# A change to a kernel

A Trainium2 kernel in raw Bass. Each change is traced through the code before it is run; then its result is given, and at the end why.

## The inputs

From the reference program:

~~~python
D_MODEL = 1024
BATCH = 1
SEQ = 256
DEPTH = 2
N_MEM = 256
N_A_LAYERS = DEPTH // 2
N_B_LAYERS = DEPTH - N_A_LAYERS
QBLOCK = 128
TOK_HEADS = 12
HEAD_DIM = 64
MEM_HEADS = 4
MEM_HEAD_DIM = 64
TOK_WIDTH = TOK_HEADS * HEAD_DIM
MEM_WIDTH = MEM_HEADS * MEM_HEAD_DIM
MIX_WIDTH = TOK_WIDTH + MEM_WIDTH
MLA_Q_RANK = 256
MLA_KV_RANK = 128
MLA_NOPE = 64
MLA_ROPE = 32
MLA_V = HEAD_DIM
ROPE_THETA = 10000.0
MLA_IN = MLA_Q_RANK + MLA_KV_RANK + MLA_ROPE + MEM_WIDTH
NSA_GROUPS = 2
NSA_HPG = TOK_HEADS // NSA_GROUPS
NSA_BRANCHES = 3
CMP_LEN = 32
CMP_STRIDE = 16
CMP_HIDDEN = 256
SEL_LEN = 64
SEL_TOPK = 16
WINDOW = 512
NSA_IN = TOK_WIDTH + TOK_HEADS * NSA_BRANCHES + MEM_WIDTH
NSA_KV = NSA_BRANCHES * 2 * NSA_GROUPS * HEAD_DIM
D_FF = 2816
DN_ALPHA = (2 * DEPTH) ** 0.25
DN_BETA = (8 * DEPTH) ** -0.25
LN_EPS = 1e-5
RMS_EPS = 1e-6
NEG = -1e30
FORCE_BONUS = 1e4
N_MIXERS = 2
N_A_LAYERS_2 = (DEPTH + N_MIXERS - 1) // N_MIXERS
N_B_LAYERS_2 = DEPTH // N_MIXERS
def setup_inputs(seed=0):
    out = dict(first_inputs(seed))
    for name, value in second_inputs(seed + 1).items():
        if name != "x":
            out[name + "_2"] = value
    return out
def setup_inputs(seed=0):
    import zlib
    import numpy as np
    out = dict(_drawn_inputs(seed))
    spreads = {}
    factors = {'mla_q_norm_g': 8.0,
     'mla_kv_norm_g': 8.0,
     'cmp_pos': 3.388,
     'cmp_b1': 8.0,
     'norm_g_2': 3.07,
     'hg_norm_g_2': 8.0,
     'lru_b_a_2': 50.492,
     'lru_b_x_2': 36.223,
     'final_g_2': 8.694,
     'lru_conv_b_2': 3.328}
    for name, (base, spread) in spreads.items():
        noise = np.random.default_rng([zlib.crc32(name.encode()), seed]).standard_normal(out[name].shape)
        drawn = base * np.exp(spread * noise) if base else spread * noise
        out[name] = __import__('jax').numpy.asarray(drawn.astype(out[name].dtype))
    for name, factor in factors.items():
        out[name] = (out[name] * factor).astype(out[name].dtype)
    return out
~~~

## The kernel

This version passes the check below. Parts that the changes do not touch are left out, as marked.

~~~python
import math
from contextlib import ExitStack
import numpy as np
import concourse.bass as bass
from concourse import mybir
F32 = mybir.dt.float32
U32 = mybir.dt.uint32
BF16 = mybir.dt.bfloat16
R32 = mybir.dt.float32r
ALU = mybir.AluOpType
ACT = mybir.ActivationFunctionType
AXIS = mybir.AxisListType
P = 128
T = 256
DM = 1024
KC = DM // P
TT = T // P
DEPTH = 2
D_FF = 2816
FT = D_FF // P
HEADS, HD = 12, 64
MEM_HEADS = 4
Q_RANK, KV_RANK, ROPE = 256, 128, 32
GROUPS, HPG = 2, 6
CMP_LEN, CMP_STRIDE, CMP_HIDDEN = 32, 16, 256
N_CMP = (T - CMP_LEN) // CMP_STRIDE + 1
# ... lines 27 to 30 left out
PEER_HEADS, NKEYS, TOPK = 8, 128, 16
ALPHA = (2 * DEPTH) ** 0.25
LN_EPS, RMS_EPS = 1e-5, 1e-6
NEG = -1e30
FAR = 1e32
PIECE = 2048
SLOTS = 6
HALF = PIECE // 2
TILE_SLOTS = 6
Q_TILES = 2 * PEER_HEADS
U_TILES = Q_TILES
V_TILES = Q_TILES + NKEYS
LAYER_TILES = Q_TILES + 2 * NKEYS
N_TILES = DEPTH * LAYER_TILES
AHEAD = 3
GROUP = 4
# ... lines 47 to 53 left out
def piece_base(name):
    at = 0
# ... lines 56 to 61 left out
def columns(parts):
    at, where = 0, {}
    for name, n in parts:
        where[name] = at
        at += n
    return where, at
PARAMS, N_PARAMS = columns(
    [("ln_g", 48), ("ln_b", 48), ("q_norm", 2), ("kv_norm", 1), ("cmp_b1", 4), ("cmp_pos", 32),
     ("b_ada", 96), ("norm_g", 32), ("hg_lb", 8), ("hg_norm", 8), ("conv_w", 32),
     ("conv_b", 8), ("b_a", 16), ("b_x", 16), ("lam", 16), ("final_g", 8)])
# ... lines 72 to 78 stand in the diff
ADA_TILES = 12 * KC
ADA_STAGES = 3
ADA_PER_STAGE = ADA_TILES // ADA_STAGES
NORMS = 11
def alibi_slopes(n):
    def pow2(k):
        start = 2.0 ** (-8.0 / k)
        return [start ** (i + 1) for i in range(k)]
    c = 2 ** math.floor(math.log2(n))
    s = pow2(n) if c == n else pow2(c) + pow2(2 * c)[0::2][: n - c]
    return [float(x) for x in np.asarray(s, np.float32)]
class Chain:
    def __init__(self, engine, sem):
        self.engine, self.sem, self.n = engine, sem, 0
    def add(self, instruction):
        instruction.then_inc(self.sem, 1)
        self.n += 1
        return self.n
    def wait(self, n=None):
        self.engine.wait_ge(self.sem, self.n if n is None else n)
def build(nc, stream, tiles_in, keys_in, ada_in, c_in, xT_in, params_in, consts_in, attn_in, masks_in, out):
    ctx = ExitStack()
    with ctx:
        def sb(name, shape, dt=F32):
            return ctx.enter_context(nc.sbuf_tensor(name, shape, dt))
        semaphores = {}
        def S(name):
            if name not in semaphores:
                semaphores[name] = ctx.enter_context(nc.semaphore(name))
            return semaphores[name]
# ... lines 109 to 127 left out
        identity = consts[:, CONSTS["identity"]:CONSTS["identity"] + P]
# ... lines 129 to 133 left out
        def param(name, i):
            at = PARAMS[name] + i
            return params[:, at:at + 1]
# ... lines 137 to 145 left out
        class Place:
            def __init__(self, at, end, memory=arena):
                self.at, self.end, self.memory = at, end, memory
            def take(self, *shape):
                at = self.at
                self.at += math.prod(shape)
                assert self.at <= self.end, (self.at, self.end)
                return carve(at, *shape, memory=self.memory)
# ... lines 154 to 170 left out
        gate_rows_at = dense_at + dense.at
# ... lines 172 to 174 left out
        rows = Place(gate_rows_at, SLOTS * PIECE, ring_words)
        first_rows = rows.take(2, GROUP, NKEYS)
        second_rows = rows.take(2, GROUP, NKEYS)
        late_act = rows.take(2, T)
        a = Place(0, LATE)
# ... lines 180 to 189 stand in the diff
        c_sq = a.take(3, T)
        c_n = a.take(3, T)
        c_std = a.take(2, T)
        rope_t = a.take(4, T)
        qh = a.take(HEADS, T)
        kh = a.take(HEADS, T)
        vh = a.take(TT, HEADS * HD)
        q_mem = a.take(2, T)
# ... lines 198 to 211 stand in the diff
        ada_w = ada.take(2, DM)
        ada_prod = ada.take(2, DM)
# ... lines 214 to 220 stand in the diff
        Y = [ctx.enter_context(nc.psum_tensor(f"gather{i}", [P, 512], F32)) for i in range(4)]
        B = [ctx.enter_context(nc.psum_tensor(f"turn{i}", [P, 512], F32)) for i in range(4)]
        sum_banks = [B[1], B[0], B[2], B[3]]
# ... lines 224 to 228 left out
        def mm(out, lhsT, rhs, start, stop):
            return nc.tensor.matmul(out, lhsT, rhs, start=start, stop=stop, skip_group_check=True)
# ... lines 231 to 249 left out
        def tile_mm(out, t, k, high, low, start, stop):
            cols = slice(k * P, (k + 1) * P)
# ... lines 252 to 257 left out
        def project_pair(q, bank, src, ready=None):
# ... lines 259 to 316 left out
        def heads_filled(n):
            q0 = piece_base("mla_up")
# ... lines 319 to 377 stand in the diff
        hg_kb = hg.take(2 * HG_HEADS, P)
        hg_bf = hg.take(2 * HG_HEADS, P)
# ... lines 380 to 404 left out
        pr.at = BEFORE * T
# ... lines 406 to 420 left out
        def _(pe):
# ... lines 422 to 435 left out
            def ffn(m):
# ... lines 437 to 439 left out
                def half(i, b, turns):
# ... lines 441 to 498 left out
            def mem_kv(m, bank_free):
# ... lines 500 to 508 left out
                for s in range(TT):
                    for k in range(KC):
                        last = mm(B[1][:, s * T:(s + 1) * T], memT[:, k, s * P:(s + 1) * P], w[:, k, :],
                                  k == 0, k == KC - 1)
# ... lines 513 to 555 stand in the diff
                    arrive(pe, q0 + i)
                    project_pair(q0 + i, B[i], xT, normed(0) if i == 0 else None).then_inc(piece_done, 1)
                pe.wait_ge(S("latent_squares"), 1)
                for k in range(2):
                    mm(B[3][:, 0:T], mean_mat, c_sq[:, k, :], k == 0, k == 1)
                mm(B[3][:, T:2 * T], mean_mat, c_sq[:, 2, :], True, True).then_inc(S("latent_sums"), 1)
# ... lines 562 to 596 left out
            def shared_keys():
# ... lines 598 to 609 left out
                pe.wait_ge(S("shared_s"), 2)
                for i in range(4):
# ... lines 612 to 615 left out
                    for r in range(16):
                        last = mm(B[i][:, 0:GROUPS * N_CMP], w[:, r, :], cmp_in[:, i // 2, r, :],
                                  r == 0, r == 15)
                    last.then_inc(piece_done, 1)
                arrive(pe, q0 + 4)
# ... lines 621 to 631 stand in the diff
                q0 = piece_base("nsa_in")
                for i in range(4):
                    arrive(pe, q0 + i)
                    project_pair(q0 + i, B[i], xT, normed(3) if i == 0 else None).then_inc(piece_done, 1)
                arrive(pe, q0 + 4)
                w = slot(q0 + 4, KC, HEADS * 3)
                for s in range(TT):
                    for k in range(KC):
                        last = mm(Y[0][:, s * 64:s * 64 + HEADS * 3], xT[:, k, s * P:(s + 1) * P],
                                  w[:, k, :], k == 0, k == KC - 1)
                last.then_inc(piece_done, 1)
            def hgrn():
# ... lines 644 to 683 left out
                for b4 in range(4):
                    pe.wait_ge(S("hg_far"), b4 + 1)
                    for j in range(4):
                        hc = 4 * b4 + j
                        h, c = hc // 2, hc % 2
                        dst = B[b4][:, j * P:(j + 1) * P]
# ... lines 690 to 737 left out
            def peer(l):
# ... lines 739 to 765 left out
                def gates(j, turns=0):
# ... lines 767 to 773 left out
                def down(n, turns=0, first=False, final=False):
# ... lines 775 to 777 left out
                    for tt in range(TT):
                        hh = expert_high[:, n % 4, tt * P:(tt + 1) * P].bitcast(R32)
                        hl = expert_low[:, n % 4, tt * P:(tt + 1) * P].bitcast(R32)
                        for b in range(2):
                            cols = slice(b * HALF // 2, (b + 1) * HALF // 2)
                            bank = Y[2 * tt + b][:, :]
                            vh = tile_high[:, t % AHEAD, cols].bitcast(R32)
# ... lines 785 to 791 left out
                def turn_sums():
                    for tt in range(TT):
                        for b in range(2):
                            pe.wait_ge(S(("sums_moved_s", "sums_moved_v")[b]), 2 * l + tt + 1)
                            for k in range(4 * b, 4 * b + 4):
                                at = k % 2 * T + tt * P
# ... lines 798 to 845 left out
            attend(0)
            mixer_out(0)
            norm_sums(1)
# ... lines 849 to 855 stand in the diff
            mem_kv(1, lambda i: pe.wait_ge(S("nsa_q_ready"), i + 1))
            pe.wait_ge(S("nsa_q_ready"), 4)
# ... lines 858 to 872 left out
        def _(act):
            def run(out, in_, func, **kw):
                return nc.scalar.activation(out, in_, func, **kw)
            def norm_roots(i):
# ... lines 877 to 886 left out
                run(std, B[1][:, 0:T], ACT.Sqrt, bias=eps[:, (0 if i < 6 else 1):(1 if i < 6 else 2)],
                    scale=1.0).then_inc(S("std_ready"), 1)
            def source_high(stage, src, ready, src_high=src_high):
                for b in range(4):
# ... lines 891 to 893 left out
                    run(src_high[:, sl, :].bitcast(R32), src[:, sl, :], ACT.Copy).then_inc(S("source_high"), 1)
            def weight_high(q, i, b, turns=0):
                if b == 0:
                    arrive(act, q, turns)
                run(w_high[:, 2 * (i % 2) + b, :].bitcast(R32), ring[:, q % SLOTS, b * HALF:(b + 1) * HALF],
                    ACT.Copy).then_inc(S("high_ready"), 1)
            def ffn(m):
                q0 = piece_base(f"ffn{m}")
                def ada_sum(i, turns):
# ... lines 903 to 905 left out
                    run(prod, prod, ACT.Copy, accum_out=mod[:, bass.ds(tile, 1)]).then_inc(S("ada_summed"), 1)
# ... lines 907 to 934 left out
            def mem_evac(m):
                q0 = piece_base(f"mem{m}")
                act.wait_ge(piece_done, q0 + 1)
                run(k_mem[:, :, :], B[0][:, :], ACT.Copy).then_inc(S("mem_ready"), 1)
                act.wait_ge(piece_done, q0 + 3)
                run(v_mem[:, :, :], B[1][:, :], ACT.Copy).then_inc(S("mem_ready"), 1)
            def attend(m):
                us, u0 = UNITS[m], UNIT_BASE[m]
                last = len(us)
                pair = 0
                for n in range(last + 5):
                    if n < last:
# ... lines 947 to 961 stand in the diff
                        pair += 1
                assert pair == PAIRS
            def mla():
                q0 = piece_base("mla_in")
                act.wait_ge(piece_done, q0 + 3)
                run(q_mem[:, :, :], B[2][:, :], ACT.Copy, scale=HD ** -0.5).then_inc(S("q_mem_ready"), 1)
# ... lines 968 to 970 left out
                run(c_std[:, 0, :], B[3][:, 0:T], ACT.Sqrt, bias=eps[:, 1:2], scale=float(DM / Q_RANK))\
# ... lines 972 to 974 left out
                scale = (HD + ROPE) ** -0.5
# ... lines 976 to 983 left out
                for i in range(4):
                    act.wait_ge(*heads_filled(i + 12))
                    run(vh[:, i // 2, i % 2 * 384:(i % 2 + 1) * 384], B[i % 4][:, 0:384], ACT.Copy)\
                        .then_inc(S("heads_s"), 1)
            def shared():
                q0 = piece_base("nsa_kv")
                for i, dst in ((2, ksel), (3, kwin)):
                    act.wait_ge(piece_done, q0 + i + 1)
                    run(dst[:, :, :], B[i][:, :], ACT.Copy).then_inc(S("shared_s"), 1)
                act.wait_ge(piece_done, q0 + 5)
                run(vsw[:, :, :], Y[0][:, :], ACT.Copy).then_inc(S("shared_s"), 1)
# ... lines 995 to 1006 stand in the diff
                    act.wait_ge(piece_done, q0 + i + 1)
                    dst = qh[:, 2 * i:2 * i + 2, :] if i < 3 else q_mem[:, :, :]
                    run(dst, B[i][:, :], ACT.Copy, scale=HD ** -0.5).then_inc(S("nsa_q_ready"), 1)
                act.wait_ge(piece_done, q0 + 5)
                for s in range(TT):
                    run(gate_t[:, s, :], Y[0][:, s * 64:s * 64 + HEADS * 3], ACT.Sigmoid)\
                        .then_inc(S("gates_raw"), 1)
            def hgrn():
                q0 = piece_base("hg_in")
                def take(i):
                    act.wait_ge(piece_done, q0 + i + 1)
                    dst, func = ((hg_bf, ACT.Sigmoid), (hg_bb, ACT.Sigmoid), (hg_q, ACT.Copy))[i // 4]
                    b4 = i % 4
                    run(dst[:, 4 * b4:4 * b4 + 4, :], B[b4][:, :], func).then_inc(S("hg_taken"), 1)
# ... lines 1021 to 1036 left out
                for li in range(8):
# ... lines 1038 to 1042 left out
                    else:
                        run(hg_g[:, 2 * i:2 * i + 2, :], Y[i][:, :], ACT.Silu).then_inc(S("hg_gates"), 1)
# ... lines 1045 to 1048 left out
                run(both[0][:, :, 0, :], both[1][:, :, 0, :], ACT.Exp).then_inc(S("hg_decays"), 1)
                run(both[0][:, :, 1, :], both[2][:, :, 1, :], ACT.Exp).then_inc(S("hg_decays"), 1)
                run(hg_ek[0][:, :, :], hg_ek[0][:, :, :], ACT.Exp).then_inc(S("hg_decays"), 1)
                act.wait_ge(S("hg_level"), 32)
                for b4 in range(4):
                    act.wait_ge(S("hg_level"), 33 + b4)
                    run(hg_far[:, 4 * b4:4 * b4 + 4, :], Y[b4][:, :], ACT.Copy).then_inc(S("hg_far"), 1)
# ... lines 1056 to 1061 left out
                for b4 in range(4):
                    act.wait_ge(S("hg_o_sums"), b4 + 1)
                    run(hg_std[:, 4 * b4:4 * b4 + 4, :], Y[b4][:, :], ACT.Sqrt, bias=eps[:, 1:2],
                        scale=float(DM / P)).then_inc(S("hg_o_std"), 1)
            def lru():
# ... lines 1067 to 1069 left out
                run(sp_t[:, 1, :], sp_t[:, 0, :], ACT.Exp, scale=-1.0).then_inc(S("lam_exp"), 1)
# ... lines 1071 to 1081 left out
                def gates(i):
                    for j in range(4):
# ... lines 1084 to 1088 left out
                        dst = (lru_r, lru_i)[i % 2][i // 2]
                        name = ("b_a", "b_x")[i % 2]
                        for f in range(2):
                            k = 2 * j + f
                            run(dst[:, k, :], B[n % 4][:, f * T:(f + 1) * T], ACT.Sigmoid,
                                bias=param(name, KC * (i // 2) + k), scale=1.0).then_inc(S("lru_taken"), 1)
# ... lines 1095 to 1239 left out
        def _(dve):
# ... lines 1241 to 1268 left out
            def norm_rms(i):
# ... lines 1270 to 1276 left out
                for k in range(KC):
                    chain.wait(first + k // 2 + 1)
# ... lines 1279 to 1287 left out
            def residual(r, ready, banks=Y):
                l, n = r // 2, r % 2
                for k in range(KC):
                    if k % 2 == 0:
                        dve.wait_ge(*ready[k // 2])
                    at = 48 * l + 24 * n + 16 + k
# ... lines 1294 to 1296 left out
            def source_low(stage, src, src_high=src_high, src_low=src_low):
                for b in range(4):
                    dve.wait_ge(S("source_high"), 4 * stage + b + 1)
                    sl = slice(2 * b, 2 * b + 2)
                    V.tensor_tensor(src_low[:, sl, :].bitcast(R32), src[:, sl, :], src_high[:, sl, :],
                                    ALU.subtract).then_inc(S("source_ready"), 1)
            def weight_low(stage, q, i, b, turns=0, loop=6):
                cols = slice(b * HALF, (b + 1) * HALF)
                dve.wait_ge(S("high_ready"), part_base(stage) + 2 * i + b + 1 + 2 * loop * turns)
                V.tensor_tensor(ring_low[:, q % SLOTS, cols].bitcast(R32), ring[:, q % SLOTS, cols],
                                w_high[:, 2 * (i % 2) + b, :], ALU.subtract).then_inc(S("low_ready"), 1)
            def hidden_parts(n4, n, full, high, ready):
# ... lines 1309 to 1311 left out
                V.tensor_tensor(hid_low[:, n4, :].bitcast(R32), hidden[:, n4, :], hid_high[:, n4, :],
                                ALU.subtract).then_inc(S(ready), 1)
# ... lines 1314 to 1341 left out
            def mla():
# ... lines 1343 to 1353 left out
                chain.wait()
                chain.add(V.tensor_tensor(rope_t[r, 2, :], rope_t[r, 0, :], rope_t[r, 1, :], ALU.add))
                chain.wait()
                V.tensor_copy(kh[r, :, :], wide(rope_t[r, 2, :], HEADS)).then_inc(S("rope_key_ready"), 1)
                dve.wait_ge(S("latent_std"), 2)
                chain.add(V.reciprocal(c_std[:, :, :], c_std[:, :, :]))
                chain.wait()
# ... lines 1361 to 1364 left out
                cos, sin = attn_const("rope_q", T)[r, :], attn_const("rope_q", T)[sw, :]
                for i in range(6):
# ... lines 1367 to 1370 left out
                    chain.add(V.tensor_tensor(rope_t[r, 2:4, :], bank[r, :, :], wide(cos, 2), ALU.mult))
                    chain.wait()
                    V.tensor_tensor(qh[r, 2 * i:2 * i + 2, :], rope_t[r, 0:2, :], rope_t[r, 2:4, :],
# ... lines 1374 to 1406 stand in the diff
                    dve.wait_ge(piece_done, q0 + j + 1)
                    bank = B[j][:, :].rearrange("p (a t) -> p a t", t=T)
# ... lines 1409 to 1415 stand in the diff
                        end = 2 * r + CMP_STRIDE * (N_CMP - 1) + 1
                        V.tensor_scalar(cmp_in[:, j, r, :].rearrange("p (g n) -> p g n", n=N_CMP),
                                        z2[:, 2 * j:2 * j + 2, 2 * r:end:CMP_STRIDE],
                                        param("cmp_pos", 16 * j + r), None, ALU.add)\
                            .then_inc(S("blocks_ready"), 1)
            def nsa():
                chain.add(V.memset(probs_c[:, :, :], 0.0))
                dve.wait_ge(S("gates_raw"), 2)
                for s in range(TT):
                    g = gate_t[:, s, 0:3 * HEADS:3]
                    at = ATTN["cmp_valid"] + s
                    last = V.tensor_scalar(g, g, attn[:, at:at + 1], None, ALU.mult)
                last.then_inc(S("gates_ready"), 1)
            def adaptive():
                lb = params[:, PARAMS["hg_lb"]:PARAMS["hg_lb"] + KC]
                V.tensor_tensor(lb_t[:, 0, :], lb, lb, ALU.subtract).then_inc(S("lb_shifted"), 1)
                dve.wait_ge(S("lb_exp"), 1)
                chain.add(V.reciprocal(lb_t[:, 2, :], lb_t[:, 1, :]))
                chain.wait()
                chain.add(V.tensor_tensor(lb_t[:, 3, :], lb_t[:, 1, :], lb_t[:, 2, :], ALU.mult))
                chain.wait()
                chain.add(V.tensor_tensor(lb_t[:, 0, :], lb_t[:, 3, :], lb_t[:, 3, :], ALU.subtract))
                chain.wait()
# ... lines 1439 to 1442 left out
                chain.wait()
                for n in range(4):
                    at = 24 * n + KC
# ... lines 1446 to 1448 left out
                chain.wait()
            def hgrn():
                q0 = piece_base("hg_in")
                def halves(buf):
                    return buf.rearrange("p (h c) t -> p h c t", c=2)
                for d, (f, kf) in enumerate(((hg_bf, hg_kf), (hg_bb, hg_kb))):
# ... lines 1455 to 1461 left out
                    chain.wait()
# ... lines 1463 to 1468 left out
                chain.wait()
                def exponents(li):
                    half = HG_LEVELS[li]
# ... lines 1472 to 1483 left out
                def factors(li):
                    half = HG_LEVELS[li]
# ... lines 1486 to 1491 left out
                def merge(li):
                    for b4 in range(4):
                        dve.wait_ge(S("hg_level"), 4 * li + b4 + 1)
                        dst = hg_near[:, 4 * b4:4 * b4 + 4, :]
                        src = B[b4][:, :].rearrange("p (a t) -> p a t", t=P)
                        if li == 0:
                            ins = V.tensor_copy(dst, src)
                        else:
                            m = masks[:, li * P:(li + 1) * P].bitcast(U32)
                            ins = V.copy_predicated(dst, wide(m, 4), src)
                        ins.then_inc(S("hg_merged"), 1)
# ... lines 1503 to 1627 left out
            def peer(l):
# ... lines 1629 to 1746 left out
                for tt in range(TT):
                    dve.wait_ge(*((S("rows_summed"), 3 * l + 2) if tt == 0 else (tile_done, t0 + LAYER_TILES)))
                    V.tensor_copy(row_sums[:, 2 * tt + 1, :], Y[2 * tt + 1][:, :]).then_inc(S("sums_moved_v"), 1)
# ... lines 1750 to 1822 left out
def constants():
# ... lines 1824 to 1830 left out
    attn = np.zeros((P, N_ATTN), np.float32)
    half = ROPE // 2
    freq = np.float32(10000.0) ** (-np.arange(half, dtype=np.float32) / np.float32(half))
    ang = np.arange(T, dtype=np.float32)[None, :] * freq[:, None]
    cos, sin = np.cos(ang), np.sin(ang)
    for name, scale in (("rope_k", 1.0), ("rope_q", (HD + ROPE) ** -0.5)):
        at = ATTN[name]
        attn[HD:HD + ROPE, at:at + T] = np.concatenate([cos, cos]) * scale
        attn[HD + ROPE:P, at:at + T] = np.concatenate([-sin, sin]) * scale
    t = np.arange(TT)[None, :, None] * P + np.arange(P)[:, None, None]
    s = np.arange(T)[None, None, :]
    attn[:, ATTN["future"]:ATTN["future"] + TT * T] = (s > t).reshape(P, -1)
# ... lines 1843 to 1850 stand in the diff
    for li, h in enumerate(HG_LEVELS):
        m = (s == t) if h == 0 else (s // (2 * h) == t // (2 * h)) & (s // h != t // h)
        masks[:, li * P:(li + 1) * P] = m
    return consts, attn, masks
def tiles(w):
    rows, cols = w.shape
    return w.reshape(rows // P, P, cols // P, P).transpose(2, 1, 0, 3)
# ... lines 1858 to 1868 left out
def lay_out(i):
# ... lines 1870 to 1874 left out
    for m in range(2 * DEPTH):
        w_gu, w_down = i["ffn_w_gu"][m // 2, m % 2], i["ffn_w_down"][m // 2, m % 2]
        gate, up = tiles(w_gu[:, :D_FF]), tiles(w_gu[:, D_FF:])
# ... lines 1878 to 1896 left out
    mem = moving(i["mem"][0].T)
# ... lines 1898 to 1920 left out
    gates = []
# ... lines 1922 to 1934 left out
    keys = i["peer_keys_2"].reshape(DEPTH, 16, NKEYS, P).transpose(0, 3, 1, 2)
    def cols(a):
# ... lines 1937 to 1944 left out
    consts, attn, masks = constants()
# ... lines 1946 to 1957 left out
def kernel(**inputs):
# ... lines 1959 to 1962 left out
    args = [nc.dram_tensor(name, a.shape, mybir.dt.from_np(a.dtype), kind="ExternalInput").ap()
            for name, a in arrays.items()]
    args.append(nc.dram_tensor("out", (P, KC, T), F32, kind="ExternalOutput").ap())
# ... lines 1966 to 1968 left out
~~~

## The check

Each version is built for the chip and then run in the instruction-level simulator with its race detector on. The run must end, and the outputs must be finite and agree with the reference within bounds. A version can fail by a data race, a semaphore race, a deadlock, NaN or inf, wrong values, a read of memory that it has not written, or a refusal by the build. The simulator fills memory that was never written with NaN and refuses most reads of bytes that still belong to an earlier tile. The race detector takes semaphore waits and drains, with what follows from them, as order. Queue order serves between TensorE's matmuls and transposes, except in the row-tile case below; on another engine it does not order a compute instruction's write after an earlier compute instruction's read, whatever the distance. It also counts as data races, when nothing orders them, two engines on one PSUM bank and 32-partition quadrant, reads included; two matmuls from different row tiles of one tiling mode into one bank and quadrant; and two Pool instructions in which different Q7 cores both read or both write the same 16 partitions, the cores being counted from each operand's start partition. A wait on an engine's compute instruction covers its earlier compute instructions. Most reads of SBUF or PSUM bytes last written under another tensor's name are refused, padding included.

## Change 1, to the kernel above

~~~diff
--- before.py
+++ after.py
@@ -72,7 +72,8 @@
 CONSTS, N_CONSTS = columns([("identity", P), ("mean", P), ("iota", P), ("ones", P), ("eps", 2)])
 ATTN, N_ATTN = columns(
     [("rope_k", T), ("rope_q", T), ("future", TT * T), ("distance", TT * T),
-     ("cmp_distance", TT * N_CMP), ("cmp_valid", TT)])
+     ("cmp_bias", TT * HEADS * N_CMP), ("cmp_valid", TT)])
+CMP_PITCH = 16
 HG_LEVELS = [64, 32, 16, 8, 4, 2, 1, 0]
 N_MASKS = len(HG_LEVELS) * P
 FFN_PIECES = 33
@@ -180,10 +181,10 @@
         attn = a.take(N_ATTN)
         masks = a.take(N_MASKS)
         masks_end = a.at
-        ksel = a.take(GROUPS, T)
-        kwin = a.take(GROUPS, T)
+        shared_k = a.take(2, GROUPS, T)
+        ksel, kwin = shared_k[:, 0, :, :], shared_k[:, 1, :, :]
         vsw = a.take(TT, 2 * GROUPS * HD)
-        kcmp = a.take(GROUPS, N_CMP)
+        kcmp = a.take(GROUPS, 2 * CMP_PITCH)
         vcmp = a.take(GROUPS, HD)
         phase = a.at
         c_lat = a.take(3, T)
@@ -198,14 +199,17 @@
         k_mem = a.take(2, T)
         v_mem = a.take(TT, MEM_HEADS * HD)
         oT = a.take(KC, T)
-        biased = a.take(3, T)
-        probs = a.take(4, T)
-        probs_c = a.take(4, P)
-        probsT = a.take(3, T)
-        n_units = 2 * (HEADS + MEM_HEADS) + HEADS * 6 + 2 * MEM_HEADS
-        neg_max = a.take(n_units)
-        row_sum = a.take(n_units)
-        row_inv = a.take(n_units)
+        biased = a.take(2, 2 * T)
+        probs = a.take(4, 2 * T)
+        probsT = a.take(3, 4 * P)
+        n_units = HEADS + 2 * HEADS + 2 * MEM_HEADS
+        neg_max = a.take(2 * n_units)
+        row_sum = a.take(2 * n_units)
+        row_inv = a.take(2 * n_units)
+        cmp_s = a.take(TT, HEADS * N_CMP)
+        cmp_stat = a.take(3, TT * HEADS)
+        probs_c = a.take(TT, HEADS * 2 * CMP_PITCH)
+        probs_cT = a.take(HEADS // 4, T)
         gate_t = a.take(TT, HEADS * 3)
         ada = Place(phase, NKEYS // 2 * T)
         c_row = ada.take(DM)
@@ -214,7 +218,8 @@
         b = Place(phase, LATE)
         z2 = b.take(2 * GROUPS, T)
         cmp_in = b.take(2, 16, GROUPS * N_CMP)
-        cmp_hid = b.take(2, 2, GROUPS * N_CMP)
+        cmp_hid = b.take(2, GROUPS * N_CMP)
+        cmp_hid_v = b.take(2, GROUPS, P)
         peer_keys = carve(BEFORE * T - 16 * NKEYS, 16, NKEYS)
         def attn_const(name, n):
             return attn[:, ATTN[name]:ATTN[name] + n]
@@ -319,59 +324,44 @@
             if n in (3, 11, 15):
                 return piece_done, q0 + (3, 11, 15).index(n) + 1
             return S("heads_filled"), n + 1 - (n > 3) - (n > 11)
-        def unit(kind, h, tt):
-            half = HD * (h % 2)
-            u = dict(head=h, tt=tt, half=half, kind=kind, gate=None)
+        def unit(kind, i, tt):
             cols = slice(tt * P, (tt + 1) * P)
+            w = T if kind == "mem" else P * (tt + 1)
+            u = dict(kind=kind, index=i, tt=tt, w=w, slope=None, gates=None)
             if kind == "mla":
-                w = P * (tt + 1)
-                u.update(w=w, q=qh[0:96, h, cols], k=kh[0:96, h, 0:w], bias=("future", NEG),
-                         v=[vh[:, s, h * HD:(h + 1) * HD] for s in range(tt + 1)])
+                u.update(pair=i, halves=[0, HD], slope=NEG,
+                         scores=[(qh[0:96, 2 * i + r, cols], kh[0:96, 2 * i + r, 0:w]) for r in range(2)],
+                         v=[[vh[:, s, (2 * i + r) * HD:(2 * i + r + 1) * HD] for s in range(tt + 1)]
+                            for r in range(2)])
             elif kind == "mem":
-                r = slice(half, half + HD)
-                u.update(w=T, q=q_mem[r, h // 2, cols], k=k_mem[r, h // 2, :], bias=None,
-                         v=[v_mem[:, s, h * HD:(h + 1) * HD] for s in range(TT)])
+                u.update(pair=HEADS // 2 + i, halves=[0, HD],
+                         scores=[(q_mem[r * HD:(r + 1) * HD, i, cols], k_mem[r * HD:(r + 1) * HD, i, :])
+                                 for r in range(2)],
+                         v=[[v_mem[:, s, (2 * i + r) * HD:(2 * i + r + 1) * HD] for s in range(TT)]
+                            for r in range(2)])
             else:
-                g, r = h // HPG, slice(half, half + HD)
-                branch = ("cmp", "sel", "win").index(kind)
-                u.update(q=qh[r, h // 2, cols], gate=gate_t[:, tt, 3 * h + branch:3 * h + branch + 1])
-                slope = -alibi_slopes(HEADS)[h]
-                if kind == "cmp":
-                    u.update(w=N_CMP, k=kcmp[r, g, :], bias=("cmp_distance", slope), v=[vcmp[:, g, :]])
-                else:
-                    w = P * (tt + 1)
-                    base = g * HD + (GROUPS * HD if kind == "win" else 0)
-                    u.update(w=w, k=(ksel if kind == "sel" else kwin)[r, g, 0:w],
-                             bias=("distance", slope),
-                             v=[vsw[:, s, base:base + HD] for s in range(tt + 1)])
+                g, half = i // HPG, HD * (i % 2)
+                keys = shared_k[half:half + HD, :, g, 0:w]
+                u.update(pair=i // 2, halves=[half, half], slope=-alibi_slopes(HEADS)[i],
+                         scores=[(qh[half:half + HD, i // 2, cols], keys)],
+                         gates=[gate_t[:, tt, 3 * i + 1 + r:3 * i + 2 + r] for r in range(2)],
+                         v=[[vsw[:, s, (r * GROUPS + g) * HD:(r * GROUPS + g + 1) * HD] for s in range(tt + 1)]
+                            for r in range(2)])
+            u["closes"] = tt == TT - 1 and (kind != "nsa" or i % 2 == 1)
+            u["opens"] = tt == 0 and (kind != "nsa" or i % 2 == 0)
             return u
         def units(m):
-            found = []
-            for h in range(HEADS):
-                for tt in range(TT):
-                    for kind in (("mla",) if m == 0 else ("cmp", "sel", "win")):
-                        found.append(unit(kind, h, tt) | dict(pair=h // 2))
-            for h in range(MEM_HEADS):
-                for tt in range(TT):
-                    found.append(unit("mem", h, tt) | dict(pair=HEADS // 2 + h // 2))
-            for n, u in enumerate(found):
-                group = (u["pair"], u["head"], u["tt"])
-                before = found[n - 1] if n else None
-                after = found[n + 1] if n + 1 < len(found) else None
-                u["first"] = before is None or (before["pair"], before["head"], before["tt"]) != group
-                u["last"] = after is None or (after["pair"], after["head"], after["tt"]) != group
-                u["closes"] = after is None or after["pair"] != u["pair"]
-            return found
+            heads = [("mla", i) for i in range(HEADS // 2)] if m == 0 else [("nsa", h) for h in range(HEADS)]
+            return [unit(kind, i, tt) for kind, i in heads + [("mem", i) for i in range(MEM_HEADS // 2)]
+                    for tt in range(TT)]
         UNITS = [units(0), units(1)]
         UNIT_BASE = [0, len(UNITS[0])]
         PAIRS = KC
+        def two_rows(flat, w):
+            return flat[:, 0:2 * w].rearrange("p (r s) -> p r s", s=w)
         def bias_of(u):
-            name, scale = u["bias"]
-            width = N_CMP if name == "cmp_distance" else T
-            m = attn_const(name, TT * width)
-            return m[:, u["tt"] * width:u["tt"] * width + u["w"]], scale
-        def probs_of(u, n, w):
-            return probs_c[:, n % 4, 0:w] if u["kind"] == "cmp" else probs[:, n % 4, 0:w]
+            m = attn_const("future" if u["kind"] == "mla" else "distance", TT * T)
+            return m[:, u["tt"] * T:u["tt"] * T + u["w"]].unsqueeze(1).to_broadcast([P, 2, u["w"]])
         hg = Place(masks_end, LATE)
         hg_q = hg.take(2 * HG_HEADS, P)
         hg_kf = hg.take(2 * HG_HEADS, P)
@@ -513,43 +503,79 @@
                 last.then_inc(piece_done, 2)
             def attend(m):
                 us, u0 = UNITS[m], UNIT_BASE[m]
+                def compressed_scores():
+                    for tt in range(TT):
+                        for p in range(HEADS // 2):
+                            at = (tt * HEADS + 2 * p) * CMP_PITCH
+                            last = mm(Y[3][:, at:at + 2 * CMP_PITCH], qh[:, p, tt * P:(tt + 1) * P],
+                                      kcmp[:, 2 * p // HPG, :], True, True)
+                    last.then_inc(S("cmp_filled"), 1)
+                def compressed_turn():
+                    pe.wait_ge(S("cmp_scaled"), 1)
+                    for tt in range(TT):
+                        for b in range(HEADS // 4):
+                            last = nc.tensor.transpose(Y[2 + tt][:, b * P:(b + 1) * P],
+                                                       probs_c[:, tt, b * P:(b + 1) * P], identity)
+                        last.then_inc(S("cmp_turned"), 1)
+                def compressed_sum(h):
+                    if h == 0:
+                        pe.wait_ge(S("cmpT_ready"), 2)
+                    half, rows = HD * (h % 2), slice(2 * CMP_PITCH * (h % 4), 2 * CMP_PITCH * (h % 4 + 1))
+                    return mm(Y[h // 2 % 4][half:half + HD, 0:T], vcmp[rows, h // HPG, :],
+                              probs_cT[rows, h // 4, :], False, True)
                 for n in range(len(us) + 4):
                     if n < len(us):
                         u = us[n]
+                        w = u["w"]
                         if n == 0 or u["kind"] != us[n - 1]["kind"]:
                             for name, count in ready_for(m, u["kind"]):
                                 pe.wait_ge(S(name), count)
                         if n >= 2:
-                            pe.wait_ge(S("scores_ready" if us[n - 2]["bias"] else "probs_ready"), u0 + n - 1)
-                        mm(B[n % 2][:, 0:u["w"]], u["q"], u["k"], True, True).then_inc(S("scores_filled"), 1)
+                            pe.wait_ge(S("probs_ready" if us[n - 2]["kind"] == "mem" else "scores_ready"), u0 + n - 1)
+                        for r, (q, k) in enumerate(u["scores"]):
+                            dst = B[n % 2][:, r * w:(r + 1) * w] if len(u["scores"]) == 2 else two_rows(B[n % 2], w)
+                            last = mm(dst, q, k, True, True)
+                        last.then_inc(S("scores_filled"), 1)
+                    if m == 1 and n == 1:
+                        compressed_scores()
+                    if m == 1 and n == 4:
+                        compressed_turn()
                     if 3 <= n < len(us) + 3:
                         j = n - 3
                         u = us[j]
                         pe.wait_ge(S("probs_scaled"), u0 + j + 1)
                         if j >= 2:
                             pe.wait_ge(S("probsT_ready"), u0 + j - 1)
-                        for s in range(len(u["v"])):
-                            src = probs_of(u, j, P) if u["kind"] == "cmp" else probs[:, j % 4, s * P:(s + 1) * P]
-                            last = nc.tensor.transpose(B[2 + j % 2][:, s * P:(s + 1) * P], src, identity)
+                        blocks = 2 * u["w"] // P
+                        for s in range(blocks):
+                            last = nc.tensor.transpose(B[2 + j % 2][:, s * P:(s + 1) * P],
+                                                       probs[:, j % 4, s * P:(s + 1) * P], identity)
                         last.then_inc(S("probs_turned"), 1)
                     if n >= 4:
                         j = n - 4
                         u = us[j]
                         pe.wait_ge(S("probsT_ready"), u0 + j + 1)
-                        if u["pair"] >= 4 and u["first"]:
+                        if u["opens"] and u["pair"] >= 4:
                             pe.wait_ge(S("mix_ready"), PAIRS * m + u["pair"] - 3)
                         acc = Y[u["pair"] % 4]
-                        for s, v in enumerate(u["v"]):
-                            last = mm(acc[u["half"]:u["half"] + HD, u["tt"] * P:(u["tt"] + 1) * P], v,
-                                      probsT[:, j % 3, s * P:(s + 1) * P],
-                                      u["first"] and s == 0, u["last"] and s == len(u["v"]) - 1)
+                        per_row = u["w"] // P
+                        for r, half in enumerate(u["halves"]):
+                            own = u["kind"] != "nsa"
+                            for s, v in enumerate(u["v"][r]):
+                                at = (r * per_row + s) * P
+                                last = mm(acc[half:half + HD, u["tt"] * P:(u["tt"] + 1) * P], v,
+                                          probsT[:, j % 3, at:at + P],
+                                          s == 0 and (own or (r == 0 and u["tt"] == 0)),
+                                          own and s == per_row - 1)
+                        if u["kind"] == "nsa" and u["tt"] == TT - 1:
+                            last = compressed_sum(u["index"])
                         last.then_inc(S("head_done"), 1)
             def ready_for(m, kind):
                 if kind == "mla":
                     return [("heads_s", 16), ("heads_v", 6), ("rope_key_ready", 1), ("mem_ready", 2)]
                 if kind == "mem":
                     return [("mem_ready", 2 * (m + 1))]
-                return [("nsa_q_ready", 4), ("gates_ready", 1), ("mem_ready", 4)]
+                return [("nsa_q_ready", 4), ("gates_ready", 1), ("mem_ready", 4), ("shared_s", 6)]
             def mla_projections():
                 q0 = piece_base("mla_in")
                 for i in range(3):
@@ -621,11 +647,10 @@
                 w = slot(q0 + 4, 3, P)
                 pe.wait_ge(S("cmp_hidden"), 4)
                 for k in range(2):
-                    mm(Y[1][:, 0:GROUPS * N_CMP], w[:, k, :], cmp_hid[:, 0, k, :], k == 0, k == 1)
+                    mm(Y[1][:, 0:GROUPS * N_CMP], w[:, k, :], cmp_hid[:, k, :], k == 0, k == 1)
                 for g in range(GROUPS):
                     for k in range(2):
-                        last = mm(Y[2][0:N_CMP, g * HD:(g + 1) * HD],
-                                  cmp_hid[:, 1, k, g * N_CMP:(g + 1) * N_CMP],
+                        last = mm(Y[2][:, g * HD:(g + 1) * HD], cmp_hid_v[:, k, g, :],
                                   w[:, 2, k * HD:(k + 1) * HD], k == 0, k == 1)
                 last.then_inc(piece_done, 1)
             def nsa_projections():
@@ -849,7 +874,7 @@
             ffn(1)
             norm_sums(2)
             shared_keys()
-            pe.wait_ge(S("shared_s"), 5)
+            pe.wait_ge(S("shared_s"), 6)
             ffn(2)
             norm_sums(3)
             nsa_projections()
@@ -947,15 +972,27 @@
                         u = us[n]
                         w = u["w"]
                         act.wait_ge(S("scores_ready"), u0 + n + 1)
-                        src = biased[:, n % 3, 0:w] if u["bias"] else B[n % 2][:, 0:w]
-                        run(probs_of(u, n, w), src, ACT.Exp, bias=neg_max[:, u0 + n:u0 + n + 1], scale=1.0,
-                            accum_out=row_sum[:, u0 + n:u0 + n + 1]).then_inc(S("probs_ready"), 1)
+                        src = two_rows(B[n % 2] if u["kind"] == "mem" else biased[:, n % 2, :], w)
+                        for r in range(2):
+                            c = 2 * (u0 + n) + r
+                            ins = run(two_rows(probs[:, n % 4, :], w)[:, r, :], src[:, r, :], ACT.Exp,
+                                      bias=neg_max[:, c:c + 1], scale=1.0, accum_out=row_sum[:, c:c + 1])
+                        ins.then_inc(S("probs_ready"), 1)
+                    if m == 1 and n == 1:
+                        act.wait_ge(S("cmp_shifted"), 1)
+                        run(cmp_s[:, :, :], cmp_s[:, :, :], ACT.Exp).then_inc(S("cmp_exp"), 1)
                     if 3 <= n < last + 3:
                         j = n - 3
-                        w = P * len(us[j]["v"])
+                        w = 2 * us[j]["w"]
                         act.wait_ge(S("probs_turned"), u0 + j + 1)
                         run(probsT[:, j % 3, 0:w], B[2 + j % 2][:, 0:w], ACT.Copy)\
                             .then_inc(S("probsT_ready"), 1)
+                    if m == 1 and n == 4:
+                        for tt in range(TT):
+                            act.wait_ge(S("cmp_turned"), tt + 1)
+                            run(probs_cT[:, :, tt * P:(tt + 1) * P],
+                                Y[2 + tt][:, 0:HEADS // 4 * P].rearrange("p (b t) -> p b t", t=P), ACT.Copy)\
+                                .then_inc(S("cmpT_ready"), 1)
                     if n >= 5 and us[n - 5]["closes"]:
                         act.wait_ge(S("head_done"), u0 + n - 4)
                         run(oT[:, pair, :], Y[pair % 4][:, 0:T], ACT.Copy).then_inc(S("mix_ready"), 1)
@@ -995,12 +1032,20 @@
                 q0 = piece_base("cmp")
                 for i in range(4):
                     act.wait_ge(piece_done, q0 + i + 1)
-                    run(cmp_hid[:, i // 2, i % 2, :], B[i][:, 0:GROUPS * N_CMP], ACT.Gelu_apprx_tanh,
-                        bias=param("cmp_b1", i), scale=1.0).then_inc(S("cmp_hidden"), 1)
+                    dst, src = cmp_hid[:, i % 2, :], B[i][:, 0:GROUPS * N_CMP]
+                    if i >= 2:
+                        act.wait_ge(S("cmp_cleared"), 2)
+                        dst = cmp_hid_v[:, i % 2, :, :].rearrange("p g (c n) -> p g c n", c=4)[:, :, :, 0:N_CMP]
+                        src = src.rearrange("p (g n) -> p g n", n=N_CMP).unsqueeze(2)\
+                            .to_broadcast([P, GROUPS, 4, N_CMP])
+                    run(dst, src, ACT.Gelu_apprx_tanh, bias=param("cmp_b1", i), scale=1.0)\
+                        .then_inc(S("cmp_hidden"), 1)
                 act.wait_ge(piece_done, q0 + 5)
-                run(kcmp[:, :, :], Y[1][:, 0:GROUPS * N_CMP], ACT.Copy).then_inc(S("shared_s"), 1)
-                act.wait_ge(S("vcmp_cleared"), 1)
-                run(vcmp[0:N_CMP, :, :], Y[2][0:N_CMP, 0:GROUPS * HD], ACT.Copy).then_inc(S("shared_s"), 1)
+                for r in range(2):
+                    rows, cols = slice(r * HD, (r + 1) * HD), slice(r * CMP_PITCH, r * CMP_PITCH + N_CMP)
+                    run(kcmp[rows, :, cols], Y[1][rows, 0:GROUPS * N_CMP].rearrange("p (g n) -> p g n", n=N_CMP),
+                        ACT.Copy).then_inc(S("shared_s"), 1)
+                run(vcmp[:, :, :], Y[2][:, 0:GROUPS * HD], ACT.Copy).then_inc(S("shared_s"), 1)
             def nsa():
                 q0 = piece_base("nsa_in")
                 for i in range(4):
@@ -1374,33 +1419,67 @@
                                     ALU.add).then_inc(S("heads_v"), 1)
             def attend(m):
                 us, u0 = UNITS[m], UNIT_BASE[m]
+                def heads(x):
+                    return x.rearrange("p t (h n) -> p (t h) n", n=N_CMP)
+                def compressed_shift():
+                    dve.wait_ge(S("cmp_filled"), 1)
+                    src = Y[3][:, 0:TT * HEADS * CMP_PITCH].rearrange("p (h n) -> p h n", n=CMP_PITCH)[:, :, 0:N_CMP]
+                    bias = attn_const("cmp_bias", TT * HEADS * N_CMP).rearrange("p (h n) -> p h n", n=N_CMP)
+                    s = heads(cmp_s)
+                    chain.add(V.tensor_tensor(s, src, bias, ALU.add))
+                    chain.wait()
+                    chain.add(V.tensor_reduce(cmp_stat[:, 0, :], s, AXIS.X, ALU.max))
+                    chain.wait()
+                    V.tensor_tensor(s, s, cmp_stat[:, 0, :].unsqueeze(2).to_broadcast([P, TT * HEADS, N_CMP]),
+                                    ALU.subtract).then_inc(S("cmp_shifted"), 1)
+                def compressed_scale():
+                    dve.wait_ge(S("cmp_exp"), 1)
+                    s = heads(cmp_s)
+                    chain.add(V.tensor_reduce(cmp_stat[:, 1, :], s, AXIS.X, ALU.add))
+                    chain.wait()
+                    chain.add(V.reciprocal(cmp_stat[:, 1, :], cmp_stat[:, 1, :]))
+                    chain.wait()
+                    gates = gate_t[:, :, :].rearrange("p t (h b) -> p t h b", b=3)[:, :, :, 0]
+                    chain.add(V.tensor_tensor(cmp_stat[:, 2, :].rearrange("p (t h) -> p t h", t=TT),
+                                              cmp_stat[:, 1, :].rearrange("p (t h) -> p t h", t=TT), gates, ALU.mult))
+                    chain.wait()
+                    V.tensor_tensor(probs_c[:, :, :].rearrange("p t (h n) -> p (t h) n", n=2 * CMP_PITCH)[:, :, 0:N_CMP],
+                                    s, cmp_stat[:, 2, :].unsqueeze(2).to_broadcast([P, TT * HEADS, N_CMP]), ALU.mult)\
+                        .then_inc(S("cmp_scaled"), 1)
                 for n in range(len(us) + 1):
                     if n < len(us):
                         u = us[n]
                         w = u["w"]
                         dve.wait_ge(S("scores_filled"), u0 + n + 1)
-                        src = B[n % 2][:, 0:w]
-                        if u["bias"]:
-                            bias, scale = bias_of(u)
-                            chain.add(V.scalar_tensor_tensor(biased[:, n % 3, 0:w], bias, scale, src,
+                        src = two_rows(B[n % 2], w)
+                        if u["slope"] is not None:
+                            with_bias = two_rows(biased[:, n % 2, :], w)
+                            chain.add(V.scalar_tensor_tensor(with_bias, bias_of(u), u["slope"], src,
                                                              ALU.mult, ALU.add))
                             chain.wait()
-                            src = biased[:, n % 3, 0:w]
-                        V.tensor_reduce(neg_max[:, u0 + n:u0 + n + 1], src, AXIS.X, ALU.max, negate=True)\
+                            src = with_bias
+                        c = 2 * (u0 + n)
+                        V.tensor_reduce(neg_max[:, c:c + 2], src, AXIS.X, ALU.max, negate=True)\
                             .then_inc(S("scores_ready"), 1)
+                    if m == 1 and n == 1:
+                        compressed_shift()
                     if n >= 1:
                         j = n - 1
                         u = us[j]
-                        c = u0 + j
-                        dve.wait_ge(S("probs_ready"), c + 1)
-                        chain.add(V.reciprocal(row_inv[:, c:c + 1], row_sum[:, c:c + 1]))
+                        c = 2 * (u0 + j)
+                        dve.wait_ge(S("probs_ready"), u0 + j + 1)
+                        chain.add(V.reciprocal(row_inv[:, c:c + 2], row_sum[:, c:c + 2]))
                         chain.wait()
-                        p = probs_of(u, j, u["w"])
-                        if u["gate"] is None:
-                            ins = V.tensor_scalar(p, p, row_inv[:, c:c + 1], None, ALU.mult)
-                        else:
-                            ins = V.tensor_scalar(p, p, row_inv[:, c:c + 1], u["gate"], ALU.mult, ALU.mult)
+                        for r in range(2):
+                            p = two_rows(probs[:, j % 4, :], u["w"])[:, r, :]
+                            inv = row_inv[:, c + r:c + r + 1]
+                            if u["gates"] is None:
+                                ins = V.tensor_scalar(p, p, inv, None, ALU.mult)
+                            else:
+                                ins = V.tensor_scalar(p, p, inv, u["gates"][r], ALU.mult, ALU.mult)
                         ins.then_inc(S("probs_scaled"), 1)
+                    if m == 1 and n == 2:
+                        compressed_scale()
             def shared():
                 q0 = piece_base("nsa_kv")
                 for j in range(2):
@@ -1409,7 +1488,8 @@
                     g = slice(2 * j, 2 * j + 2)
                     chain.add(V.tensor_copy(z2[0:HD, g, :], bank[0:HD, :, :]))
                     chain.add(V.tensor_copy(z2[HD:P, g, 0:T - 1], bank[HD:P, :, 1:T]))
-                V.memset(vcmp[:, :, :], 0.0).then_inc(S("vcmp_cleared"), 1)
+                V.memset(kcmp[:, :, :], 0.0).then_inc(S("cmp_cleared"), 1)
+                V.memset(cmp_hid_v[:, :, :, :], 0.0).then_inc(S("cmp_cleared"), 1)
                 chain.wait()
                 for j in range(2):
                     for r in range(16):
@@ -1843,8 +1923,10 @@
     attn[:, ATTN["distance"]:ATTN["distance"] + TT * T] = np.where(s > t, FAR, t - s).reshape(P, -1)
     start = np.arange(N_CMP)[None, None, :] * CMP_STRIDE
     seen = start + CMP_LEN - 1 <= t
-    away = np.where(seen, t - (start + (CMP_LEN - 1) * 0.5), FAR)
-    attn[:, ATTN["cmp_distance"]:ATTN["cmp_distance"] + TT * N_CMP] = away.reshape(P, -1)
+    away = np.where(seen, t - (start + (CMP_LEN - 1) * 0.5), FAR).astype(np.float32)
+    slopes = np.asarray(alibi_slopes(HEADS), np.float32)
+    attn[:, ATTN["cmp_bias"]:ATTN["cmp_bias"] + TT * HEADS * N_CMP] = \
+        (-slopes[None, None, :, None] * away[:, :, None, :]).reshape(P, -1)
     attn[:, ATTN["cmp_valid"]:ATTN["cmp_valid"] + TT] = seen[:, :, 0]
     masks = np.zeros((P, N_MASKS), np.float32)
     s, t = np.arange(P)[:, None], np.arange(P)[None, :]
~~~

### Trace

1. The diff, hunk by hunk:
 - Constants: `cmp_distance` (30 columns) becomes `cmp_bias` (2·12·15 = 360); `CMP_PITCH = 16`.
 - Arena: `shared_k` joins ksel and kwin; kcmp becomes 2×32; biased 2×512, probs 4×512, probsT 3×512; cmp_s, cmp_stat, probs_c, probs_cT are new or reshaped; cmp_hid is halved and cmp_hid_v added.
 - `unit`/`units`: one unit is now two score rows (two heads, or the sel and win branches).
 - PE attend: two score matmuls in `B[n % 2]`, and compressed_scores, compressed_turn, compressed_sum in Y banks.
 - shared_keys: V-side output of 128 rows; `shared_s` goes to 6.
 - ACT attend, shared; DVE attend, shared; host bias table.

2. Counts. m=0 has 6 mla pairs ×2 + 2 mem ×2 = 16 units. m=1 has 24 + 4 = 28. The total of 44 equals n_units = 12+24+8. UNIT_BASE is [0, 16]. `shared_s` increments are ksel, kwin, vsw, two kcmp halves and vcmp = 6, which matches both waits.

3. Space. Growth in words: attn 330, kcmp 34, biased 256, probs 1024, probsT 768, stats −72, cmp_s 360, cmp_stat 72, probs_c 256, probs_cT 768, about 3800 words or 15 KB per partition. LATE stands in omitted lines, so no total can be formed.

4. Are biased, probs and probsT reused safely? DVE writes biased slot n%2 for unit n; in iteration n−1 it waited for `probs_ready` u0+n−1, which is unit n−2's read. ACT writes probs slot n%4; in iteration n−1 it waited for `probs_turned` u0+n−3, which covers unit n−4. ACT writes probsT for j after `probs_turned` u0+j+1, issued in PE trip j+3, while unit j−3 was consumed in trip j+1. A wait on the engine's instruction covers earlier ones, so these hold.

5. Are the score banks handed over? PE at n≥2 waits for unit n−2: `scores_ready` where DVE is the last reader, `probs_ready` for mem, where ACT reads B directly. At n=14 in m=0, unit 12 is mem, so the wait is `probs_ready` 13. Between units the bank is ordered.

6. What about the two matmuls inside one unit? The lines are:
`for r, (q, k) in enumerate(u["scores"]): dst = B[n % 2][:, r * w:(r + 1) * w] ...; last = mm(dst, q, k, True, True)`.
For mla both operands start at partition 0 and span 96, so both use the same rows of the array. For nsa there is one matmul. For mem:
`scores=[(q_mem[r * HD:(r + 1) * HD, i, cols], k_mem[r * HD:(r + 1) * HD, i, :]) for r in range(2)]`.
At m=0, n=12: i=0, tt=0, w=256. Matmul r=0 contracts partitions 0–63 and writes B[0] columns 0–255, partitions 0–127. Matmul r=1 contracts partitions 64–127 and writes B[0] columns 256–511, partitions 0–127.

7. Does anything separate them? K=64 at start 0 and K=64 at start 64 are two row tiles of one tiling mode. Both write 128 partitions of the one 2 KiB bank B[0], all four quadrants. No wait lies between the two `mm` calls; the only increment is on `last`. The Trainium skill's PSUM page states that different row tiles may not access one PSUM bank at once, and that this raises the collision error or gives wrong sums; disjoint columns do not help. Matmul program order does not serve across row tiles of one tiling mode that write one bank and quadrant. The removed form had one head per unit, `q_mem[r, h // 2, cols]`, alternating B[0]/B[1], with a wait on the unit two back before a bank was reused, so two row tiles never met unordered in a bank. The fault stands, on all 4 mem units of m=0 and 4 of m=1.

8. Does the second `start=True` also damage data? It clears bits over the bank but leaves the data of columns 0–255, and each product is a single matmul. Values stay right in order.

9. Remaining PE places. compressed_scores: K=128 with block-diagonal kcmp; rows 0–63 fill columns 0–14, rows 64–127 fill 16–30, the rest cleared by memset before `cmp_cleared` 2. ACT waits on that at i=2, before its kcmp writes. Columns reach 24·16 = 384 of 512.

10. compressed_sum row tiles: h%4 picks rows 0, 32, 64 or 96 with K=32. Y[0] low half sees h=0 and 8, both rows 0–31; the high half sees 1 and 9, both rows 32–63. Y[1] has rows 64 and 96. Within a bank and quadrant the 32-row tile never changes. The preceding sums are K=128, another tiling mode, so the "one tiling mode" clause is not met; whether queue order between such modes is accepted is not stated by the Trainium skill. This remains a lesser doubt.

11. NSA accumulation. Head 0: start at tt=0, r=0, s=0 clears the bits of the bank on the half's two quadrants. Columns 128–255 at tt=1 find clear bits and overwrite, then add; compressed_sum adds over 0–255. Head 1 uses partitions 64–127, separate quadrants. Numbers agree.

12. Deadlock walk, m=1. PE n=1 fills scores 2, then `cmp_filled`. DVE n=1 gives `scores_ready`, then shift and `cmp_shifted`, then waits for probs_ready of unit 0, given in ACT n=0. ACT n=1 gives probs_ready, then cmp_exp. DVE n=2 scales, then `cmp_scaled`. PE n=4 fills scores 4, then turns into Y[2], Y[3]; DVE's read of Y[3] precedes `cmp_shifted`. ACT n=4 needs scores_ready 5 and probs_turned 2, both available; then it reads the Y banks and gives `cmpT_ready` 2. PE n=5 waits on that at h=0. Pairs 2 and 3 write Y[2], Y[3] later. No cycle.

13. New reads. cmp_hid_v's gaps are zeroed, so vcmp rows 15–31 of each copy are zeros; probs_c padding is zeroed by the memset in nsa() with `chain.wait()` inside compressed_scale. Four-dimensional ACT patterns (P, 2, 4, 15) fit the limit. No NaN source appears.

14. Weighing. The certain fault is step 7: in the first layer's memory attention, two unordered matmuls from row tiles 0 and 64 write one bank and all its quadrants. It is met on every schedule, before any m=1 doubt. Space is one earlier refusal possible, and it cannot be settled. The forecast is a data race on PSUM bank B[0] at unit 12.

Verdict before the run: it fails with a data race (chance of passing: 6 in 100).

### Result

The version failed with a data race.

~~~text
PsumBankConflict: PSUM bank conflict (core 0): PE WRITE(turn0) and the earlier PE WRITE(turn0) both use PSUM bank 4, partitions 0-31, and nothing orders them: the earlier instruction is PE instruction #1798 and engine PE is only synchronized with PE instructions through #1787. PSUM collision: two Tensor Engine matmuls from different row tiles (stationary operands at SBUF partitions 0 and 64, tiling mode 64x128) write the same PSUM bank quadrant (partitions 0-127 and 0-127) without ordering. The PE array runs different row tiles of one tiling mode concurrently; on trn2 this is NRT error 1004 (PSUM_COLLISION) at 4 or more fp32 columns per matmul and silently wrong sums at 1-2 columns.
Prior Instruction I-1474 :  PE Matmult wait:S[scores_ready]>=11 out=[dt.float32@turn0_set:[[512, 128], [1, 256]]] in=[dt.float32@arena_set+16682:[[32768, 64], [1, 256]], dt.float32@arena_set+16170:[[32768, 64], [1, 128]]] start_tensor_calc=True stop_tensor_calc=True tile_size=(64, 128) tile_position=(0, 0) 
Current Instruction I-1475 :  PE Matmult out=[dt.float32@turn0_set+256:[[512, 128], [1, 256]]] in=[dt.float32@arena_set+2113834:[[32768, 64], [1, 256]], dt.float32@arena_set+2113322:[[32768, 64], [1, 128]]] start_tensor_calc=True stop_tensor_calc=True tile_size=(64, 128) tile_position=(64, 0)  update:S[scores_filled]++1
~~~

## Trying a fix

Steps 6 and 7 found this fault. I-1474 and I-1475 are the two score matmuls of memory unit 12: `scores_ready>=11` is its wait at m=0, n=12, row tiles 0 and 64 are `r`, and both write turn0. A repair must order the second after the first.

~~~diff
--- before.py
+++ after.py
@@ -536,4 +536,7 @@
                             dst = B[n % 2][:, r * w:(r + 1) * w] if len(u["scores"]) == 2 else two_rows(B[n % 2], w)
                             last = mm(dst, q, k, True, True)
+                            if u["kind"] == "mem" and r == 0:
+                                last.then_inc(S("mem_row_filled"), 1)
+                                pe.wait_ge(S("mem_row_filled"), 4 * m + n - len(us) + 5)
                         last.then_inc(S("scores_filled"), 1)
                     if m == 1 and n == 1:
~~~

The wait puts row tile 64 after the completed matmul of row tile 0. Counts are 1 to 4 for n=12 to 15 at m=0, and 5 to 8 for n=24 to 27 at m=1. Bank reuse two units later already has `probs_ready`. No space is added, only one semaphore. The remaining risk is in the second layer, which the first fault hid: the 32-row matmuls of `compressed_sum`, though each bank quadrant keeps one row tile, and the new four-dimensional patterns. Chance of passing: 79 in 100.

The patched version passed the check.

The run confirms that the ordered `mem` scores pass, and with them the second layer's `compressed_sum` and four-dimensional patterns; the patched version was not run on a chip. The wait cures the fault: it holds the second matmul until the first completes. It gives up the overlap of the two row tiles. Ordering is not the only repair, though the try says that one must order them: pairing heads `i` and `i + 2` in the `mem` branch of `unit` would give both matmuls the same rows and need no wait. The two heads' value sums would then belong to two different pairs and Y banks, so `pair`, `halves` and the opening and closing of the banks would have to change too.

## Why change 1 failed

The Trainium skill's PSUM page gives the rule: different row tiles of one tiling mode may not write one bank and quadrant at once. Before the change a unit held one head, the next unit used the other bank, and reuse of a `mem` unit's bank waited on `probs_ready`.

A chip would be harmed: that page measured error 1004 at 4 or more fp32 columns, and here there are 256. This kernel on a chip: not run.

The trace in hindsight. The forecast was right. Steps 6 and 7 decided it and hold. Step 12 has a slip of count: by the count that gives "scores 2" at PE n=1, PE n=4 fills scores 5, not 4. Its conclusion does not change. Step 3 rested on the omitted `LATE`; the result settles that the build had space, since the simulator ran. Step 10 left open whether the K=32 sums after K=128 sums in one bank are accepted. The patched version keeps `compressed_sum` and passes, so the checker accepts it; the chip is not settled by that. The compressed branch and the m=1 order that steps 9 and 11 to 13 traced also stand in the patched version.

To carry over. When a change puts two matmuls with K of 64 or less into one PSUM bank without a wait between them, compare the start partitions of their operands: different row tiles of one tiling mode that write a common quadrant can collide even on disjoint columns, and TensorE program order does not separate them.
